# A change to a kernel

A Trainium2 kernel in Tile. Each change is traced through the code before it is run; then its result is given, and at the end why.

## The inputs

From the reference program:

~~~python
D_MODEL = 1024
BATCH = 1
SEQ = 512
DEPTH = 2
GRID_W = 64
Q_BLOCK = 128
ROPE_THETA = 10000.0
EPS = 1e-6
GQA_HEADS = 8
GQA_KV_HEADS = 2
GQA_GROUP = GQA_HEADS // GQA_KV_HEADS
GQA_HEAD_DIM = 64
GQA_WIDTH = GQA_HEADS * GQA_HEAD_DIM
GQA_KV_WIDTH = GQA_KV_HEADS * GQA_HEAD_DIM
MLA_HEADS = 8
MLA_Q_RANK = 256
MLA_KV_RANK = 128
MLA_NOPE_DIM = 64
MLA_ROPE_DIM = 32
MLA_V_DIM = 64
MLA_QK_DIM = MLA_NOPE_DIM + MLA_ROPE_DIM
MLA_WIDTH = MLA_HEADS * MLA_V_DIM
MIX_WIDTH = GQA_WIDTH + MLA_WIDTH
IN_SIZES = (GQA_WIDTH, GQA_KV_WIDTH, GQA_KV_WIDTH, MLA_Q_RANK, MLA_KV_RANK + MLA_ROPE_DIM)
IN_WIDTH = sum(IN_SIZES)
IN_OFFSETS = tuple(int(v) for v in np.cumsum(IN_SIZES)[:-1])
MEM_TOKENS = 256
MEM_HEADS = 4
MEM_HEAD_DIM = 128
MEM_WIDTH = MEM_HEADS * MEM_HEAD_DIM
N_EXPERTS = 16
EXPERT_FF = 512
EC_CAPACITY_FACTOR = 2
kernel_name = "hybrid_gqa_mla_memxattn_ecmoe_encoder"
_drawn_inputs = setup_inputs
def setup_inputs(seed: int = 0) -> dict:
    key = jax.random.key(seed)
    ks = iter(jax.random.split(key, 32))
    L = DEPTH
    def w(shape, fan_in):
        return jax.random.normal(next(ks), shape, jnp.float32) * fan_in ** -0.5
    def gain(shape):
        return 1.0 + 0.02 * jax.random.normal(next(ks), shape, jnp.float32)
    return {
        "x": jax.random.normal(next(ks), (BATCH, SEQ, D_MODEL), jnp.float32),
        "mem": jax.random.normal(next(ks), (BATCH, MEM_TOKENS, D_MODEL), jnp.float32),
        "ln_mix": gain((L, D_MODEL)),
        "w_in": w((L, D_MODEL, IN_WIDTH), D_MODEL),
        "gqa_q_norm": gain((L, GQA_HEAD_DIM)),
        "gqa_k_norm": gain((L, GQA_HEAD_DIM)),
        "mla_q_norm": gain((L, MLA_Q_RANK)),
        "mla_kv_norm": gain((L, MLA_KV_RANK)),
        "w_q_b": w((L, MLA_Q_RANK, MLA_HEADS * MLA_QK_DIM), MLA_Q_RANK),
        "w_kv_b": w((L, MLA_KV_RANK, MLA_HEADS * (MLA_NOPE_DIM + MLA_V_DIM)), MLA_KV_RANK),
        "out_norm_gqa": gain((L, GQA_WIDTH)),
        "out_norm_mla": gain((L, MLA_WIDTH)),
        "w_o": w((L, MIX_WIDTH, D_MODEL), MIX_WIDTH),
        "ln_mem": gain((L, D_MODEL)),
        "ln_mem_kv": gain((L, D_MODEL)),
        "w_mem_q": w((L, D_MODEL, MEM_WIDTH), D_MODEL),
        "w_mem_kv": w((L, D_MODEL, 2 * MEM_WIDTH), D_MODEL),
        "w_mem_o": w((L, MEM_WIDTH, D_MODEL), MEM_WIDTH),
        "ln_ffn": gain((L, D_MODEL)),
        "w_router": w((L, D_MODEL, N_EXPERTS), D_MODEL),
        "w_gate": w((L, N_EXPERTS, D_MODEL, EXPERT_FF), D_MODEL),
        "w_up": w((L, N_EXPERTS, D_MODEL, EXPERT_FF), D_MODEL),
        "w_down": w((L, N_EXPERTS, EXPERT_FF, D_MODEL), EXPERT_FF),
        "ln_final": gain((D_MODEL,)),
    }
def setup_inputs(seed=0):
    import zlib
    import numpy as np
    out = dict(_drawn_inputs(seed))
    spreads = {}
    factors = {'gqa_q_norm': 4.102,
     'gqa_k_norm': 3.811,
     'mla_q_norm': 3.646,
     'out_norm_gqa': 3.047,
     'out_norm_mla': 3.247,
     'ln_mem': 8.0,
     'ln_mem_kv': 8.0,
     'ln_ffn': 3.802,
     'ln_final': 2.922}
    for name, (base, spread) in spreads.items():
        noise = np.random.default_rng([zlib.crc32(name.encode()), seed]).standard_normal(out[name].shape)
        drawn = base * np.exp(spread * noise) if base else spread * noise
        out[name] = __import__('jax').numpy.asarray(drawn.astype(out[name].dtype))
    for name, factor in factors.items():
        out[name] = (out[name] * factor).astype(out[name].dtype)
    return out
~~~

## The kernel

This version passes the check below.

~~~python
from contextlib import ExitStack
import numpy as np
import concourse.bass as bass
import concourse.tile as tile
from concourse import mybir
from concourse._compat import with_exitstack
F32 = mybir.dt.float32
F32R = mybir.dt.float32r
AF = mybir.ActivationFunctionType
ALU = mybir.AluOpType
AX = mybir.AxisListType
PSUM = bass.MemoryType.PSUM
P = 128
D = 1024
S = 512
L = 2
NB = S // P
ND = D // P
EPS = 1e-6
NE = 16
CAP = 64
FF = 512
EW_KEEP = 2
EW_A = 20
EW_B = 8
P_BUFS = 5
B4 = 12
LA = 4
EARLY = [(1, 3), (2, 1), (2, 3), (3, 0), (3, 1), (3, 2)]
@with_exitstack
def kernel_body(ctx: ExitStack, tc: tile.TileContext, a: dict, out: bass.AP):
    nc = tc.nc
    const = ctx.enter_context(tc.tile_pool(name="const", bufs=1))
    ew = ctx.enter_context(tc.tile_pool(name="ew", bufs=EW_KEEP))
    ps = ctx.enter_context(tc.tile_pool(name="ps", bufs=8, space=PSUM))
    uid = [0]
    def nm(s):
        uid[0] += 1
        return f"{s}_{uid[0]}"
    def bank():
        return ps.tile([P, 512], F32, tag="ps", name=nm("ps"))
    x = const.tile([P, NB, D], F32, name="x")
    ident = const.tile([P, P], F32, name="ident")
    nc.sync.dma_start(ident, a["ident"])
    gains = const.tile([P, L, 43], F32, name="gains")
    nc.sync.dma_start(gains, a["gains"])
    xd = a["x"].rearrange("(b p) d -> p b d", p=P)
    nc.sync.dma_start(x[:, :, 0:512], xd[:, :, 0:512])
    mhalf = const.tile([P, 16], F32, name="mhalf")
    nc.gpsimd.memset(mhalf, -0.5)
    ones = const.tile([P, 1], F32, name="ones")
    nc.gpsimd.memset(ones, 1.0)
    qkg = const.tile([P, L, 128], F32, name="qkg")
    rope_m = const.tile([P, 2, NB, 32], F32, name="rope_m")
    wr = const.tile([P, L, ND, NE], F32, name="wr")
    iota = const.tile([P, CAP], F32, name="iota")
    ident_r = const.tile([P, P], F32R, name="ident_r")
    def late_constants():
        nc.sync.dma_start(qkg, a["qkg"])
        nc.sync.dma_start(rope_m, a["rope_m"])
        nc.sync.dma_start(wr, a["wr"])
        nc.sync.dma_start(iota, a["iota"])
        nc.vector.tensor_copy(ident_r, ident)
    G_MIX, G_MEM, G_MKV, G_FFN, G_CQ, G_CKV, G_OG, G_OM = 0, 8, 16, 24, 32, 34, 35, 39
    def gain(l, base, i):
        return gains[:, l, base + i:base + i + 1]
    def rstd(pool, ss, n, width, tag="rs", eps=EPS):
        v = pool.tile([P, n], F32, tag=tag + "v", name=nm("var"), bufs=2)
        nc.vector.tensor_scalar(v, ss, 1.0 / width, eps, op0=ALU.mult, op1=ALU.add)
        r = pool.tile([P, n], F32, tag=tag, name=nm("rstd"), bufs=2)
        nc.gpsimd.tensor_tensor(out=r, in0=v, in1=mhalf[:, :n], op=ALU.pow)
        return r
    def split(dst_hi, dst_lo, src, scale=1.0):
        if isinstance(scale, float) and scale == 1.0:
            nc.scalar.copy(dst_hi, src)
            nc.vector.tensor_tensor(out=dst_lo, in0=src, in1=dst_hi.bitcast(F32), op=ALU.subtract)
        else:
            nc.scalar.activation(dst_hi, src, AF.Copy, scale=scale)
            nc.vector.scalar_tensor_tensor(out=dst_lo, in0=src, scalar=scale, in1=dst_hi.bitcast(F32),
                                           op0=ALU.mult, op1=ALU.subtract)
    class Weights:
        def __init__(self, pool, chunks):
            self.pool, self.chunks, self.made, self.i = pool, chunks, [], 0
        def make(self, ahead):
            while len(self.made) < min(self.i + ahead, len(self.chunks)):
                src, nk, n = self.chunks[len(self.made)]
                raw = self.pool.tile([P, 2, 512], F32, tag="raw", name=nm("raw"), bufs=3)
                hi = self.pool.tile([P, 2, 512], F32R, tag="whi", name=nm("whi"), bufs=2)
                lo = self.pool.tile([P, 2, 512], F32R, tag="wlo", name=nm("wlo"), bufs=2)
                nc.sync.dma_start(raw[:, :nk, :n], src)
                split(hi[:, :nk, :n], lo[:, :nk, :n], raw[:, :nk, :n])
                self.made.append((hi, lo))
        def get(self):
            self.make(2)
            self.i += 1
            return self.made[self.i - 1]
    def mm3(o, lh, ll, rh, rl, start, stop):
        nc.tensor.matmul(o, lh, rh, start=start, stop=False)
        nc.tensor.matmul(o, ll, rh, start=False, stop=False)
        nc.tensor.matmul(o, lh, rl, start=False, stop=stop)
    def square_sum(ss, src, n, scale=1.0):
        j = const.tile([P, 512], mybir.dt.bfloat16, tag="junk", name=nm("junk"), bufs=1)
        nc.scalar.activation(j[:, :n], src, AF.Square, scale=scale, accum_out=ss)
    class Norm:
        def __init__(self, src):
            self.src = src
            self.ss = const.tile([P, NB, 2], F32, tag="nss", name=nm("nss"), bufs=3)
            self.v = const.tile([P, NB], F32, tag="nv", name=nm("nv"), bufs=3)
            self.r = const.tile([P, NB], F32, tag="nr", name=nm("nr"), bufs=3)
        def half(self, b, n):
            square_sum(self.ss[:, b, n:n + 1], self.src(b)[:, n * 512:(n + 1) * 512], 512)
        def rstd(self, b):
            ss, v = self.ss[:, b, :], self.v[:, b:b + 1]
            nc.vector.tensor_scalar(v, ss[:, 0:1], 1.0 / D, EPS, op0=ALU.mult, op1=ALU.add)
            nc.vector.scalar_tensor_tensor(out=v, in0=ss[:, 1:2], scalar=1.0 / D, in1=v, op0=ALU.mult, op1=ALU.add)
            nc.gpsimd.tensor_tensor(out=self.r[:, b:b + 1], in0=v, in1=mhalf[:, :1], op=ALU.pow)
            return self.r[:, b:b + 1]
        def apply(self, b, dst):
            nc.vector.tensor_scalar(dst, self.src(b), self.rstd(b), None, op0=ALU.mult)
    def x_norm():
        return Norm(lambda b: x[:, b, :])
    def softmax_exp(pool, s, n, groups=1, scale=None):
        m = pool.tile([P, groups], F32, tag="smm", name=nm("smm"), bufs=6)
        nc.vector.tensor_reduce(out=m, in_=s.rearrange("p (g n) -> p g n", g=groups), axis=AX.X, op=ALU.max, negate=True)
        if scale is not None:
            nc.vector.tensor_scalar(m, m, scale, None, op0=ALU.mult)
        p = pool.tile([P, 512], F32, tag="P", name=nm("P"), bufs=P_BUFS)
        z = pool.tile([P, groups], F32, tag="smz", name=nm("smz"), bufs=6)
        for g in range(groups):
            nc.scalar.activation(p[:, g * n:(g + 1) * n], s[:, g * n:(g + 1) * n], AF.Exp,
                                 bias=m[:, g:g + 1], scale=1.0 if scale is None else scale,
                                 accum_out=z[:, g:g + 1])
        return p, z
    def softmax_div(pool, p, z, n, groups=1):
        rz = pool.tile([P, groups], F32, tag="smr", name=nm("smr"), bufs=6)
        nc.vector.reciprocal(out=rz, in_=z)
        for g in range(groups):
            pg = p[:, g * n:(g + 1) * n]
            nc.vector.tensor_scalar(pg, pg, rz[:, g:g + 1], None, op0=ALU.mult)
    ks2 = [[2 * i, 2 * i + 1] for i in range(4)]
    for l in range(L):
        core_s, mix_s = ExitStack(), ExitStack()
        cp = core_s.enter_context(tc.tile_pool(name=f"core{l}", bufs=1, reuse_waits="tile"))
        ap = mix_s.enter_context(tc.tile_pool(name=f"mix{l}", bufs=1, reuse_waits="tile"))
        def b4(shape, dt, n):
            return cp.tile(shape, dt, tag="b4", name=nm(n), bufs=B4)
        chunks = []
        for w, n in (("w_in_a", 384), ("w_in_b", 384), ("w_in_c", 416)):
            chunks += [(a[w][l, i], 2, n) for i in range(4)]
        chunks += [(a["w_q_b"][l, g], 2, 384) for g in range(2)]
        for g in range(2):
            chunks += [(a["w_o"][l, g, n, i], 2, 512) for n in range(2) for i in range(2)]
        for w in ("w_mem_k", "w_mem_v", "w_mem_q"):
            chunks += [(a[w][l, i], 2, 512) for i in range(4)]
        chunks += [(a["w_mem_o"][l, n, i], 2, 512) for n in range(2) for i in range(2)]
        W = Weights(cp, chunks)
        def gemm_tok(his, los, ks, n, post=()):
            acc = [bank() for _ in range(NB)]
            nk = sum(len(k) for k in ks)
            for ci, kk in enumerate(ks):
                wh, wl = W.get()
                for b in range(NB):
                    bs = slice(b * P, (b + 1) * P)
                    for j, k in enumerate(kk):
                        mm3(acc[b][:, :n], his[k][:, bs], los[k][:, bs], wh[:, j, :n], wl[:, j, :n], k == 0, k == nk - 1)
                    if (ci, b) in post:
                        post[ci, b]()
            return acc
        def transposed(xn, nblk, base, kper):
            his, los = [], []
            for d in range(ND):
                if d % kper == 0:
                    th = b4([P, kper, nblk * P], F32R, "hTh")
                    tl = b4([P, kper, nblk * P], F32R, "hTl")
                pt = bank()
                for b in range(nblk):
                    nc.tensor.transpose(pt[:, b * P:(b + 1) * P], xn(b)[:, d * P:(d + 1) * P], ident)
                split(th[:, d % kper, :], tl[:, d % kper, :], pt[:, :nblk * P], gain(l, base, d))
                his.append(th[:, d % kper, :])
                los.append(tl[:, d % kper, :])
            return his, los
        def x_transposed(base):
            return transposed(lambda b: x[:, b, :], NB, base, 2)
        W.make(1)
        if l == 0:
            nc.sync.dma_start(x[:, :, 512:1024], xd[:, :, 512:1024])
        W.make(2)
        his, los = x_transposed(G_MIX)
        mix_norm, ev = x_norm(), ap.tile([P, NB], F32, tag="ev", name=nm("ev"))
        def mix_rstd():
            for b in range(NB):
                for n in range(2):
                    mix_norm.half(b, n)
                mix_norm.rstd(b)
            nc.vector.tensor_scalar(ev, mix_norm.v, EPS, None, op0=ALU.mult)
        tabs = {}
        def rope_tables():
            if l == 0:
                late_constants()
            rope_g = ap.tile([P, 2, NB, 64], F32, tag="rope", name=nm("rope_g"))
            nc.sync.dma_start(rope_g, a["rope_g"])
            for nme, goff, sc in (("q", 0, 0.125), ("k", 64, 1.0)):
                g1 = ap.tile([P, 64], F32, tag="g1" + nme, name=nm("g1"))
                nc.gpsimd.tensor_scalar(g1, qkg[:, l, goff:goff + 64], sc, None, op0=ALU.mult)
                tcos = ap.tile([P, NB, 64], F32, tag="tc" + nme, name=nm("tc"))
                tsin = ap.tile([P, NB, 64], F32, tag="ts" + nme, name=nm("ts"))
                nc.gpsimd.tensor_tensor(out=tcos, in0=rope_g[:, 0], in1=g1.unsqueeze(1).broadcast_to([P, NB, 64]),
                                        op=ALU.mult)
                for hf in range(2):
                    o = slice(hf * 32, hf * 32 + 32)
                    i = slice(32 - hf * 32, 64 - hf * 32)
                    nc.gpsimd.tensor_tensor(out=tsin[:, :, o], in0=rope_g[:, 1, :, o],
                                            in1=g1[:, i].unsqueeze(1).broadcast_to([P, NB, 32]), op=ALU.mult)
                tabs[nme] = (tcos, tsin)
        qk = ap.tile([P, NB, 768], F32, tag="u12", name=nm("qk"))
        vg = ap.tile([P, NB, 128], F32, tag="vg", name=nm("vg"))
        cq = ap.tile([P, NB, 416], F32, tag="cq", name=nm("cq"))
        def rope_heads(pt, b, dst, nh, tab):
            w = nh * 64
            pt = pt[:, :w]
            j = ap.tile([P, 384], F32, tag="rsq", name=nm("rsq"))
            nc.scalar.square(j[:, :w], pt)
            ss = ap.tile([P, 8], F32, tag="rss", name=nm("rss"), bufs=2)
            nc.vector.tensor_reduce(out=ss[:, :nh], in_=j[:, :w].rearrange("p (h d) -> p h d", d=64), axis=AX.X,
                                    op=ALU.add)
            r = rstd(ap, ss[:, :nh], nh, 64, tag=f"rr{nh}", eps=ev[:, b:b + 1])
            tcos, tsin = tab
            pv = pt.rearrange("p (h d) -> p h d", d=64)
            t1 = ap.tile([P, 384], F32, tag="rt1", name=nm("rt1"), bufs=2)
            t1v = t1[:, :w].rearrange("p (h d) -> p h d", d=64)
            nc.vector.tensor_tensor(out=t1v, in0=pv, in1=tcos[:, b:b + 1, :].broadcast_to([P, nh, 64]), op=ALU.mult)
            t2 = ap.tile([P, 384], F32, tag="rt2", name=nm("rt2"), bufs=2)
            t2v = t2[:, :w].rearrange("p (h d) -> p h d", d=64)
            for hf in range(2):
                o = slice(hf * 32, hf * 32 + 32)
                i = slice(32 - hf * 32, 64 - hf * 32)
                nc.vector.tensor_tensor(out=t2v[:, :, o], in0=pv[:, :, i],
                                        in1=tsin[:, b:b + 1, o].broadcast_to([P, nh, 32]), op=ALU.mult)
            nc.gpsimd.tensor_tensor(out=t1[:, :w], in0=t1[:, :w], in1=t2[:, :w], op=ALU.add)
            for d in dst:
                nc.vector.tensor_tensor(out=d, in0=t1v, in1=r.unsqueeze(2).broadcast_to([P, nh, 64]), op=ALU.mult)
        def q_cols(b, h0, nh):
            return [qk[:, b, h0 * 64:(h0 + nh) * 64].rearrange("p (h d) -> p h d", d=64)]
        acc_a = gemm_tok(his, los, ks2, 384, post={(0, 3): lambda: (rope_tables(), mix_rstd())})
        def evac_a(b):
            kc = qk[:, b, 512:768].rearrange("p (h r d) -> p h r d", h=2, r=2)
            rope_heads(acc_a[b][:, 0:128], b, [kc[:, :, r, :] for r in range(2)], 2, tabs["k"])
            rope_heads(acc_a[b][:, 256:384], b, q_cols(b, 0, 2), 2, tabs["q"])
            nc.scalar.activation(vg[:, b, :], acc_a[b][:, 128:256], AF.Copy, scale=mix_norm.r[:, b:b + 1])
        acc_b = gemm_tok(his, los, ks2, 384, post={(0, b): lambda b=b: evac_a(b) for b in range(NB)})
        def evac_b(b):
            rope_heads(acc_b[b], b, q_cols(b, 2, 6), 6, tabs["q"])
        class Unit:
            pass
        def stage_a(u):
            u.p, u.z = softmax_exp(cp, u.pair.score(u.r, u.qb), S)
        def stage_a2(u):
            softmax_div(cp, u.p, u.z, S)
        def stage_b(u):
            if u.w % 4 == 0:
                u.pair.pt = [b4([P, NB, 256], F32, "PT") for _ in range(2)]
            u.pt = u.pair.pt
            pt = bank()
            for tb in range(NB):
                nc.tensor.transpose(pt[:, tb * P:(tb + 1) * P], u.p[:, tb * P:(tb + 1) * P], ident)
            qs = slice(u.qb % 2 * P, u.qb % 2 * P + P)
            nc.scalar.copy(u.pt[u.r][:, :, qs], pt.rearrange("p (t q) -> p t q", t=NB))
        def stage_c(u):
            if u.w % 4 != 3:
                return
            if u.w == 3:
                u.pair.o = bank()
            o = u.pair.o
            qs = slice((u.w // 4) * 256, (u.w // 4) * 256 + 256)
            for tb in range(NB):
                for r in range(2):
                    nc.tensor.matmul(o[r * 64:r * 64 + 64, qs], u.pair.v(r, tb), u.pt[r][:, tb, :],
                                     start=tb == 0, stop=tb == NB - 1)
            if u.w == 7:
                u.pair.grp.add(o)
        class Group:
            def __init__(self, gbase, norm=None):
                self.gbase, self.norm, self.h, self.l, self.sq = gbase, norm, [], [], None
            def add(self, o):
                t = b4([P, 2, S], F32R, "oT")
                split(t[:, 0, :], t[:, 1, :], o, gain(l, self.gbase, len(self.h)))
                self.h.append(t[:, 0, :])
                self.l.append(t[:, 1, :])
                s2 = ap.tile([P, S], F32, tag="osq", name=nm("osq"), bufs=2)
                nc.scalar.square(s2, o)
                if self.sq is None:
                    self.sq = s2
                else:
                    nc.gpsimd.tensor_tensor(out=self.sq, in0=self.sq, in1=s2, op=ALU.add)
            def block(self, n, b):
                if b == 0:
                    self.w = [W.get() for _ in range(2)]
                acc = bank()
                bs = slice(b * P, (b + 1) * P)
                for k in range(4):
                    wh, wl = self.w[k // 2]
                    mm3(acc, self.h[k][:, bs], self.l[k][:, bs], wh[:, k % 2, :], wl[:, k % 2, :], k == 0, k == 3)
                if n == 0 and b == 0:
                    pss = bank()
                    for i in range(NB):
                        nc.tensor.matmul(pss[:, i:i + 1], self.sq[:, i * P:(i + 1) * P], ones[:, 0:1], start=True,
                                         stop=True)
                    self.r = rstd(ap, pss[:, 0:NB], NB, 512, tag="ro")
                xs = x[:, b, n * 512:(n + 1) * 512]
                nc.vector.scalar_tensor_tensor(out=xs, in0=acc, scalar=self.r[:, b:b + 1], in1=xs,
                                               op0=ALU.mult, op1=ALU.add)
                if self.norm is not None:
                    self.norm.half(b, n)
            def pieces(self):
                return [lambda n=n, b=b: self.block(n, b) for n in range(2) for b in range(NB)]
        class Pair:
            pass
        st = {}
        msc = float(96 ** -0.5)
        grp_g = Group(G_OG)
        mem_norm = x_norm()
        grp_m = Group(G_OM, mem_norm)
        def prep_kk():
            kk = ap.tile([P, 2, 2, S], F32R, tag="k8", name=nm("kk"), bufs=2)
            st["kk"] = kk
            for h in range(2):
                pk = bank()
                for b in range(NB):
                    nc.tensor.transpose(pk[:, b * P:(b + 1) * P], qk[:, b, 512 + h * P:512 + h * P + P], ident)
                split(kk[:, h, 0, :], kk[:, h, 1, :], pk)
        def prep_q(hp):
            pq = bank()
            for b in range(NB):
                nc.tensor.transpose(pq[:, b * P:(b + 1) * P], qk[:, b, hp * P:(hp + 1) * P], ident)
            t = ap.tile([P, 2, S], F32R, tag="qm4", name=nm("qs"), bufs=4)
            for r in range(2):
                split(t[r * 64:r * 64 + 64, r, :], t[64 - r * 64:128 - r * 64, r, :], pq[r * 64:r * 64 + 64, :])
            st["q", hp] = t
        def pair_g(hp):
            pr = Pair()
            t, kk, kvh = st["q", hp], st["kk"], hp // 2
            def score(r, qb):
                s = bank()
                for i in range(2):
                    nc.tensor.matmul(s, t[:, r, qb * P:(qb + 1) * P], kk[:, kvh, i, :], start=i == 0, stop=i == 1)
                return s
            pr.score, pr.v, pr.grp = score, (lambda r, tb: vg[:, tb, kvh * 64:kvh * 64 + 64]), grp_g
            return pr
        def kr_rows():
            km = ap.tile([P, 2, 2, S], F32R, tag="k8", name=nm("km"), bufs=2)
            pt = bank()
            for b in range(NB):
                nc.tensor.transpose(pt[:96, b * P:(b + 1) * P], cq[:, b, 320:416], ident)
            for i in range(2):
                split(km[64:96, i, 0, :], km[64:96, i, 1, :], pt[64:96, :])
            st.setdefault("km", []).append(km)
        def mla_t():
            st["cqh"], st["cql"] = [], []
            for d in range(2):
                pt = bank()
                for b in range(NB):
                    nc.tensor.transpose(pt[:, b * P:(b + 1) * P], cq[:, b, d * P:(d + 1) * P], ident)
                t = b4([P, 2, S], F32R, "cqT")
                split(t[:, 0, :], t[:, 1, :], pt, gain(l, G_CQ, d))
                st["cqh"].append(t[:, 0, :])
                st["cql"].append(t[:, 1, :])
            ckvT = b4([P, 2, S], F32R, "ckvT")
            pt = bank()
            for b in range(NB):
                nc.tensor.transpose(pt[:, b * P:(b + 1) * P], cq[:, b, 256:384], ident)
            split(ckvT[:, 0, :], ckvT[:, 1, :], pt, gain(l, G_CKV, 0))
            st["ckvT"] = ckvT
        def mla_q(g, b):
            if g == 0 and b == 0:
                st["qm"] = ap.tile([P, NB, 8, 96], F32, tag="u12", name=nm("qm"))
            qm = st["qm"]
            if b == 0:
                st["wq"] = W.get()
            wh, wl = st["wq"]
            acc = bank()
            bs = slice(b * P, (b + 1) * P)
            for k in range(2):
                mm3(acc[:, :384], st["cqh"][k][:, bs], st["cql"][k][:, bs], wh[:, k, :384], wl[:, k, :384], k == 0, k == 1)
            av = acc[:, 0:384].rearrange("p (h d) -> p h d", d=96)
            dst = qm[:, b, g * 4:g * 4 + 4, :]
            rq = st["rq"][:, b:b + 1]
            nc.scalar.activation(dst[:, :, 0:64], av[:, :, 0:64], AF.Copy, scale=rq)
            t1 = ap.tile([P, 4, 32], F32, tag="mt1", name=nm("mt1"), bufs=2)
            t2 = ap.tile([P, 4, 32], F32, tag="mt2", name=nm("mt2"), bufs=2)
            for d, i, c in ((t1, av[:, :, 64:96], rope_m[:, 0, b:b + 1, :]),
                            (t2[:, :, 0:16], av[:, :, 80:96], rope_m[:, 1, b:b + 1, 0:16]),
                            (t2[:, :, 16:32], av[:, :, 64:80], rope_m[:, 1, b:b + 1, 16:32])):
                nc.vector.scalar_tensor_tensor(out=d, in0=i, scalar=rq, in1=c.broadcast_to([P, 4, c.shape[-1]]),
                                               op0=ALU.mult, op1=ALU.mult)
            nc.gpsimd.tensor_tensor(out=dst[:, :, 64:96], in0=t1, in1=t2, op=ALU.add)
        def mla_kv_load():
            st["kvraw"] = b4([P, 2, 512], F32, "kvraw")
            nc.sync.dma_start(st["kvraw"], a["w_kv_b"][l])
        def mla_kv():
            wkh = b4([P, 2, 512], F32R, "wk")
            wvh = b4([P, 2, 512], F32R, "wv")
            raw = st["kvraw"]
            split(wkh[:, 0, :], wkh[:, 1, :], raw[:, 0, :])
            split(wvh[:, 0, :], wvh[:, 1, :], raw[:, 1, :])
            st["wkh"], st["wvh"] = wkh, wvh
            st["vm"] = ap.tile([P, NB, 512], F32, tag="vm", name=nm("vm"))
        def mla_v(b):
            acc = bank()
            bs = slice(b * P, (b + 1) * P)
            ckvT, wvh, vm = st["ckvT"], st["wvh"], st["vm"]
            mm3(acc, ckvT[:, 0, bs], ckvT[:, 1, bs], wvh[:, 0, :], wvh[:, 1, :], True, True)
            nc.scalar.copy(vm[:, b, :], acc)
        def prep_mk(hp):
            km, wkh, ckvT = st["km"][hp % 2], st["wkh"], st["ckvT"]
            pk = bank()
            hs = slice(hp * P, hp * P + P)
            mm3(pk, wkh[:, 0, hs], wkh[:, 1, hs], ckvT[:, 0, :], ckvT[:, 1, :], True, True)
            for i in range(2):
                split(km[0:64, i, 0, :], km[0:64, i, 1, :], pk[i * 64:i * 64 + 64, :])
        def prep_mq(h):
            qm = st["qm"]
            pq = bank()
            for b in range(NB):
                nc.tensor.transpose(pq[:96, b * P:(b + 1) * P], qm[:, b, h, :], ident)
            t = ap.tile([P, 2, S], F32R, tag="qm4", name=nm("qmT"), bufs=4)
            split(t[:96, 0, :], t[:96, 1, :], pq[:96, :], msc)
            st["qm", h] = t
        def pair_m(hp):
            pr = Pair()
            ts = [st["qm", 2 * hp + r] for r in range(2)]
            km, vm = st["km"][hp % 2], st["vm"]
            def score(r, qb):
                s = bank()
                bs = slice(qb * P, (qb + 1) * P)
                mm3(s, ts[r][:96, 0, bs], ts[r][:96, 1, bs], km[:96, r, 0, :], km[:96, r, 1, :], True, True)
                return s
            pr.score, pr.grp = score, grp_m
            pr.v = lambda r, tb: vm[:, tb, (2 * hp + r) * 64:(2 * hp + r) * 64 + 64]
            return pr
        hooks = {}
        def at(i, f):
            hooks.setdefault(i, []).append(f)
        at(0, prep_kk)
        for hp in range(4):
            at(max(0, 8 * hp - 2), lambda hp=hp: prep_q(hp))
        at(8, mla_kv_load)
        at(14, mla_t)
        at(15, kr_rows)
        at(16, mla_kv)
        for i in range(4):
            at(17 + i, lambda i=i: mla_v(i))
        for i in range(8):
            at(23 + i, lambda i=i: mla_q(i // 4, i % 4))
        at(33, kr_rows)
        for hp in range(4):
            at(29 + 8 * hp if hp else 31, lambda hp=hp: prep_mk(hp))
            for r in range(2):
                at(30 + r + 8 * hp if hp else 31, lambda h=2 * hp + r: prep_mq(h))
        for i, f in enumerate(grp_g.pieces()):
            at(40 + 2 * i if i < 5 else 60 + 2 * i, f)
        mem_in = {}
        def mem_prelude():
            mn = [b4([P, D], F32, "mn") for _ in range(2)]
            norm = Norm(lambda b: mn[b])
            for b in range(2):
                nc.sync.dma_start(mn[b], a["mem"][:, b, :])
            for b in range(2):
                for n in range(2):
                    norm.half(b, n)
                norm.apply(b, mn[b])
            mem_in["n"] = mn
        class Stream:
            def __init__(self, makers, hooks):
                self.makers, self.hooks, self.units, self.t = makers, hooks, [], 0
                self.n = 8 * len(makers)
            def step(self):
                t, n, units = self.t, self.n, self.units
                self.t += 1
                for f in self.hooks.get(t, ()):
                    f()
                if t < n:
                    if t % 8 == 0:
                        self.cur = self.makers[t // 8]()
                    u = Unit()
                    u.pair, u.w = self.cur, t % 8
                    u.r, u.qb = u.w % 2, u.w // 2
                    units.append(u)
                    stage_a(u)
                if 0 <= t - 1 < n:
                    stage_a2(units[t - 1])
                if 0 <= t - LA < n:
                    stage_b(units[t - LA])
                if 0 <= t - LA - 1 < n:
                    stage_c(units[t - LA - 1])
            def finish(self):
                last = max(self.n + LA, max(self.hooks))
                while self.t <= last:
                    self.step()
        stream = Stream([lambda hp=hp: pair_g(hp) for hp in range(4)] + [lambda hp=hp: pair_m(hp) for hp in range(4)],
                        hooks)
        post = {(0, b): lambda b=b: evac_b(b) for b in range(NB)}
        for cb in EARLY:
            post[cb] = stream.step
        acc = gemm_tok(his, los, ks2, 416, post=post)
        css = ap.tile([P, 2, NB], F32, tag="css", name=nm("css"))
        for b in range(NB):
            r = mix_norm.r[:, b:b + 1]
            nc.scalar.activation(cq[:, b, :], acc[b][:, 0:416], AF.Copy, scale=r)
        def mla_sums(b):
            for i, sl in enumerate((slice(0, 256), slice(256, 384))):
                j = ap.tile([P, 256], F32, tag="cjunk", name=nm("cjunk"))
                c = cq[:, b, sl]
                nc.vector.scalar_tensor_tensor(out=j[:, :c.shape[-1]], in0=c, scalar=1.0, in1=c, op0=ALU.mult,
                                               op1=ALU.mult, accum_out=css[:, i, b:b + 1])
        def mla_norm():
            st["rq"] = rstd(ap, css[:, 0, :], NB, 256, tag="rcq")
            rkv = rstd(ap, css[:, 1, :], NB, 128, tag="rckv")
            kt1 = ap.tile([P, NB, 32], F32, tag="kt1", name=nm("kt1"))
            kt2 = ap.tile([P, NB, 32], F32, tag="kt2", name=nm("kt2"))
            kr = cq[:, :, 384:416]
            nc.gpsimd.tensor_tensor(out=kt1, in0=kr, in1=rope_m[:, 0], op=ALU.mult)
            nc.gpsimd.tensor_tensor(out=kt2[:, :, 0:16], in0=kr[:, :, 16:32], in1=rope_m[:, 1, :, 0:16], op=ALU.mult)
            nc.gpsimd.tensor_tensor(out=kt2[:, :, 16:32], in0=kr[:, :, 0:16], in1=rope_m[:, 1, :, 16:32], op=ALU.mult)
            nc.gpsimd.tensor_tensor(out=kr, in0=kt1, in1=kt2, op=ALU.add)
            for b in range(NB):
                nc.vector.tensor_scalar(cq[:, b, 256:384], cq[:, b, 256:384], rkv[:, b:b + 1], None, op0=ALU.mult)
        for b in range(NB):
            hooks.setdefault(len(EARLY) + 1 + b, []).append(lambda b=b: mla_sums(b))
        hooks[len(EARLY) + NB].append(mla_norm)
        at(62, mem_prelude)
        stream.finish()
        for f in grp_m.pieces():
            f()
        mix_s.close()
        mn = mem_in["n"]
        mh, ml = transposed(lambda b: mn[b], 2, G_MKV, 4)
        kT = b4([P, 4, 256], F32, "kT")
        vv = b4([P, 2, 512], F32, "vv")
        acc = [bank() for _ in range(4)]
        for i in range(4):
            wh, wl = W.get()
            for h in range(4):
                for j in range(2):
                    k = 2 * i + j
                    hs = slice(h * P, (h + 1) * P)
                    mm3(acc[h][:, :256], wh[:, j, hs], wl[:, j, hs], mh[k], ml[k], k == 0, k == 7)
        for h in range(4):
            nc.scalar.copy(kT[:, h, :], acc[h][:, :256])
        acc = [bank() for _ in range(2)]
        for i in range(4):
            wh, wl = W.get()
            for m in range(2):
                for j in range(2):
                    k = 2 * i + j
                    ms = slice(m * P, (m + 1) * P)
                    mm3(acc[m], mh[k][:, ms], ml[k][:, ms], wh[:, j, :], wl[:, j, :], k == 0, k == 7)
        for m in range(2):
            nc.scalar.copy(vv[:, m, :], acc[m])
        his, los = x_transposed(G_MEM)
        for b in range(NB):
            mem_norm.rstd(b)
        acc = [bank() for _ in range(4)]
        for i in range(4):
            wh, wl = W.get()
            for h in range(4):
                for j in range(2):
                    k = 2 * i + j
                    hs = slice(h * P, (h + 1) * P)
                    mm3(acc[h], wh[:, j, hs], wl[:, j, hs], his[k], los[k], k == 0, k == 7)
        qT = []
        for h in range(4):
            if h % 2 == 0:
                t = b4([P, 2, S], F32, "qT")
            nc.scalar.activation(t[:, h % 2, :], acc[h], AF.Copy, scale=float(128 ** -0.5))
            qT.append(t[:, h % 2, :])
        oh, ol = [], []
        units = [(hp, qb) for hp in range(2) for qb in range(NB)]
        probs = {}
        pts = {}
        la = 4
        for i in range(len(units) + la):
            if i < len(units):
                hp, qb = units[i]
                s = bank()
                bs = slice(qb * P, (qb + 1) * P)
                for r in range(2):
                    nc.tensor.matmul(s[:, r * 256:r * 256 + 256], qT[2 * hp + r][:, bs], kT[:, 2 * hp + r, :],
                                     start=True, stop=True)
                probs[i] = softmax_exp(cp, s, 256, groups=2, scale=mem_norm.r[:, qb:qb + 1])
            if 0 <= i - 1 < len(units):
                softmax_div(cp, *probs[i - 1], 256, groups=2)
            if i - la < 0:
                continue
            hp, qb = units[i - la]
            if qb == 0:
                pts = [b4([P, 2, S], F32, "PTm") for _ in range(2)]
            p, _ = probs.pop(i - la)
            bs = slice(qb * P, (qb + 1) * P)
            pt = bank()
            for j in range(4):
                nc.tensor.transpose(pt[:, j * P:(j + 1) * P], p[:, j * P:(j + 1) * P], ident)
            nc.scalar.copy(pts[0][:, :, bs], pt[:, 0:256].rearrange("p (m q) -> p m q", m=2))
            nc.vector.tensor_copy(pts[1][:, :, bs], pt[:, 256:512].rearrange("p (m q) -> p m q", m=2))
            if qb == NB - 1:
                for r in range(2):
                    o = bank()
                    for m in range(2):
                        nc.tensor.matmul(o, vv[:, m, (2 * hp + r) * P:(2 * hp + r + 1) * P], pts[r][:, m, :],
                                         start=m == 0, stop=m == 1)
                    t = b4([P, 2, S], F32R, "oTm")
                    split(t[:, 0, :], t[:, 1, :], o)
                    oh.append(t[:, 0, :])
                    ol.append(t[:, 1, :])
        ffn_norm = x_norm()
        wrg = cp.tile([P, ND, NE], F32, tag="wrg", name=nm("wrg"))
        nc.gpsimd.tensor_tensor(out=wrg, in0=wr[:, l],
                                in1=gains[:, l, G_FFN:G_FFN + 8].unsqueeze(2).broadcast_to([P, ND, NE]), op=ALU.mult)
        plg = {}
        lg = const.tile([P, NB, NE], F32, tag="lg", name=nm("lg"))
        wo = {}
        def out_block(n, b):
            if b == 0:
                wo[n] = [W.get() for _ in range(2)]
            acc = bank()
            bs = slice(b * P, (b + 1) * P)
            for k in range(4):
                wh, wl = wo[n][k // 2]
                mm3(acc, oh[k][:, bs], ol[k][:, bs], wh[:, k % 2, :], wl[:, k % 2, :], k == 0, k == 3)
            xs = x[:, b, n * 512:(n + 1) * 512]
            nc.vector.tensor_tensor(out=xs, in0=acc, in1=xs, op=ALU.add)
            ffn_norm.half(b, n)
            if n == 1:
                ffn_norm.rstd(b)
        ht = {}
        def features(n, b):
            if n == 0:
                ht[b] = b4([P, ND, P], F32, "rht")
            pt = bank()
            for i in range(4):
                d = n * 4 + i
                nc.tensor.transpose(pt[:, i * P:(i + 1) * P], x[:, b, d * P:(d + 1) * P], ident)
            src = pt.rearrange("p (d t) -> p d t", d=4)
            nc.scalar.copy(ht[b][:, n * 4:n * 4 + 2, :], src[:, 0:2])
            nc.vector.tensor_copy(ht[b][:, n * 4 + 2:n * 4 + 4, :], src[:, 2:4])
        def logits(n, b):
            if n == 0:
                plg[b] = bank()
            for d in range(n * 4, n * 4 + 4):
                nc.tensor.matmul(plg[b][:, 0:NE], ht[b][:, d, :], wrg[:, d, :], start=d == 0, stop=d == ND - 1)
        def scaled(b):
            nc.vector.tensor_scalar(lg[:, b, :], plg[b][:, 0:NE], ffn_norm.r[:, b:b + 1], None, op0=ALU.mult)
        order = [(n, b) for n in range(2) for b in range(NB)]
        for i in range(len(order) + 3):
            if i < len(order):
                out_block(*order[i])
            if 0 <= i - 1 < len(order):
                features(*order[i - 1])
            if 0 <= i - 2 < len(order):
                logits(*order[i - 2])
            if i - 3 >= NB:
                scaled(i - 3 - NB)
        core_s.close()
        moe = ExitStack()
        mp = moe.enter_context(tc.tile_pool(name=f"moe{l}", bufs=1, reuse_waits="tile"))
        ewa = moe.enter_context(tc.tile_pool(name=f"ewa{l}", bufs=EW_A, side="right", reuse_waits="tile"))
        xh = mp.tile([P, NB, D], F32R, name=nm("xh"))
        xl = mp.tile([P, NB, D], F32R, name=nm("xl"))
        aff = mp.tile([P, NB, NE], F32, name=nm("aff"))
        affr = mp.tile([P, NB, NE, 2], F32, name=nm("affr"))
        pos = mp.tile([P, 4, NB, 4], F32, name=nm("pos"))
        ewb = moe.enter_context(tc.tile_pool(name=f"ewb{l}", bufs=EW_B, reuse_waits="tile"))
        rsb = ffn_norm.r.unsqueeze(2).broadcast_to([P, NB, NE])
        mxl = mp.tile([P, NB], F32, name=nm("mxl"))
        nc.vector.tensor_reduce(out=mxl, in_=lg, axis=AX.X, op=ALU.max)
        nc.vector.tensor_tensor(out=aff, in0=lg, in1=mxl.unsqueeze(2).broadcast_to([P, NB, NE]), op=ALU.subtract)
        nc.scalar.activation(aff, aff, AF.Exp)
        zl = mp.tile([P, NB], F32, name=nm("zl"))
        nc.vector.tensor_reduce(out=zl, in_=aff, axis=AX.X, op=ALU.add)
        rzl = mp.tile([P, NB], F32, name=nm("rzl"))
        nc.vector.reciprocal(out=rzl, in_=zl)
        nc.vector.tensor_tensor(out=aff, in0=aff, in1=rzl.unsqueeze(2).broadcast_to([P, NB, NE]), op=ALU.mult)
        pT = bank()
        for b in range(NB):
            nc.tensor.transpose(pT[:NE, b * P:(b + 1) * P], aff[:, b, :], ident)
        for b in range(NB):
            nc.scalar.copy(xh[:, b, :], x[:, b, :])
            nc.gpsimd.tensor_tensor(out=xl[:, b, :], in0=x[:, b, :], in1=xh[:, b, :].bitcast(F32), op=ALU.subtract)
        nc.gpsimd.tensor_tensor(out=affr[:, :, :, 0], in0=aff, in1=rsb, op=ALU.mult)
        nc.gpsimd.tensor_copy(affr[:, :, :, 1], rsb)
        wk = mp.tile([NE, S], F32, tag="sg", name=nm("wk"))
        m8 = mp.tile([NE, CAP], F32, name=nm("m8"))
        for i in range(CAP // 8):
            src = wk if i else pT[:NE, :]
            nc.vector.max(out=m8[:, 8 * i:8 * i + 8], in_=src)
            nc.vector.match_replace(out=wk, in_to_replace=m8[:, 8 * i:8 * i + 8], in_values=src, imm_value=-1.0)
        mk = wk
        nc.vector.tensor_scalar(mk, wk, -0.5, None, op0=ALU.is_le)
        cs = mp.tile([NE, S], F32, tag="hT", name=nm("cs"))
        nc.vector.tensor_tensor_scan(out=cs, data0=ones[:NE, :].broadcast_to([NE, S]), data1=mk, initial=0.0,
                                     op0=ALU.mult, op1=ALU.add)
        nc.vector.tensor_tensor(out=cs, in0=cs, in1=mk, op=ALU.mult)
        pp = bank()
        for b in range(NB):
            nc.tensor.transpose(pp[:, b * NE:(b + 1) * NE], cs[:, b * P:(b + 1) * P], ident[:NE, :NE])
        nc.vector.tensor_copy(pos, pp[:, 0:NB * NE].rearrange("p (b g e) -> p g b e", g=4, e=4))
        ring = [(ew, "ew", EW_KEEP)] * EW_KEEP + [(ewa, "ew", EW_A)] * EW_A + [(ewb, "ew", EW_B)] * EW_B
        once = [(mp, "y", 2)] * 2 + [(mp, "xg", 3)]
        slots = ring + once + ring * (12 * NE // len(ring))
        def chunk(e, c):
            pool, tag, bufs = slots.pop(0)
            t = pool.tile([P, 1024], F32, tag=tag, name=nm("ew"), bufs=bufs)
            nc.sync.dma_start(t, a["moe"][l, e, c])
            return t
        class Experts:
            pass
        def gather(g):
            oh = mp.tile([P, NB, 256], F32R, tag="oh", name=nm("oh"), bufs=1)
            nc.vector.tensor_tensor(
                out=oh.rearrange("p b (e s) -> p (b e) s", s=CAP),
                in0=pos[:, g].rearrange("p b e -> p (b e)").unsqueeze(2).broadcast_to([P, 16, CAP]),
                in1=iota.unsqueeze(1).broadcast_to([P, 16, CAP]), op=ALU.is_equal)
            prs = [Experts() for _ in range(2)]
            for i, e in enumerate(prs):
                e.p = 2 * g + i
                e.xg = mp.tile([P, ND, P], F32, tag="xg", name=nm("xg"), bufs=3)
            def fill(d):
                pg = bank()
                for b in range(NB):
                    nc.tensor.matmul(pg[:, :256], xh[:, b, d * P:(d + 1) * P], oh[:, b, :], start=b == 0, stop=False)
                    nc.tensor.matmul(pg[:, :256], xl[:, b, d * P:(d + 1) * P], oh[:, b, :], start=False,
                                     stop=b == NB - 1)
                for i, e in enumerate(prs):
                    nc.scalar.activation(e.xg[:, d, :], pg[:, i * P:i * P + P], AF.Copy, scale=gain(l, G_FFN, d))
            for i, e in enumerate(prs):
                e.oh = oh[:, :, i * P:i * P + P]
                e.fill = [lambda d=d: fill(d) for d in range(ND)] if i == 0 else []
            return prs
        def select(e):
            pS = bank()
            pSr = pS.bitcast(F32R)
            for b in range(NB):
                nc.tensor.transpose(pSr[:, b * P:(b + 1) * P], e.oh[:, b, :], ident_r)
            e.sel = mp.tile([P, S], F32R, tag="sel", name=nm("sel"), bufs=2)
            nc.scalar.copy(e.sel, pS)
            pgt = bank()
            for b in range(NB):
                nc.tensor.matmul(pgt[:, 0:4], e.oh[:, b, :].bitcast(F32),
                                 affr[:, b, 2 * e.p:2 * e.p + 2, :].rearrange("p e c -> p (e c)"),
                                 start=b == 0, stop=b == NB - 1)
            e.gt = mp.tile([P, 2], F32, tag="gt", name=nm("gt"), bufs=2)
            nc.vector.tensor_copy(e.gt[0:64, :], pgt[0:64, 0:2])
            nc.vector.tensor_copy(e.gt[64:128, :], pgt[64:128, 2:4])
        def up_half(e, acc, w, kc):
            for j in range(4):
                k = kc * 4 + j
                if j % 2 == 0:
                    ch = [chunk(2 * e.p + i, w * 4 + k // 2) for i in range(2)]
                while e.fill and len(e.fill) > ND - 3 - k:
                    e.fill.pop(0)()
                for i in range(2):
                    nc.tensor.matmul(acc[i * 64:i * 64 + 64, :], e.xg[:, k, i * 64:i * 64 + 64],
                                     ch[i][:, j % 2 * 512:j % 2 * 512 + 512], start=k == 0, stop=k == 7)
        def hid_t(e):
            pH = bank()
            for f in range(4):
                nc.tensor.transpose(pH[:, f * P:(f + 1) * P], e.hid[:, f * P:(f + 1) * P], ident)
            e.hT = mp.tile([P, 4, P], F32, tag="hT", name=nm("hT"), bufs=1)
            nc.scalar.copy(e.hT, pH.rearrange("p (f s) -> p f s", f=4))
        def down(e):
            py = [bank() for _ in range(2)]
            for f in range(4):
                ch = [chunk(2 * e.p + i, 8 + f) for i in range(2)]
                for n in range(2):
                    for i in range(2):
                        nc.tensor.matmul(py[n][i * 64:i * 64 + 64, :], e.hT[:, f, i * 64:i * 64 + 64],
                                         ch[i][:, n * 512:n * 512 + 512], start=f == 0, stop=f == 3)
            e.y = []
            for n in range(2):
                t = mp.tile([P, 2, 512], F32R, tag="y", name=nm("y"), bufs=2)
                split(t[:, 0, :], t[:, 1, :], py[n])
                e.y.append((t[:, 0, :], t[:, 1, :]))
        def scatter(e):
            for n in range(2):
                ns = slice(n * 512, n * 512 + 512)
                for b in range(NB):
                    o = bank()
                    sl = e.sel[:, b * P:(b + 1) * P]
                    for i in range(2):
                        nc.tensor.matmul(o, sl, e.y[n][i], start=i == 0, stop=i == 1)
                    nc.vector.tensor_tensor(out=x[:, b, ns], in0=o, in1=x[:, b, ns], op=ALU.add)
                    if l == L - 1 and e.p == NE // 2 - 1:
                        last_norm.half(b, n)
        last_norm = x_norm()
        prev = None
        for g in range(4):
            for e in gather(g):
                ag = bank()
                up_half(e, ag, 0, 0)
                if prev is not None:
                    hid_t(prev)
                up_half(e, ag, 0, 1)
                if prev is not None:
                    down(prev)
                select(e)
                au = bank()
                up_half(e, au, 1, 0)
                if prev is not None:
                    scatter(prev)
                up_half(e, au, 1, 1)
                sg = mp.tile([P, FF], F32, tag="sg", name=nm("sg"), bufs=1)
                nc.scalar.activation(sg, ag, AF.Silu, scale=e.gt[:, 1:2])
                nc.vector.scalar_tensor_tensor(out=sg, in0=au, scalar=e.gt[:, 0:1], in1=sg, op0=ALU.mult, op1=ALU.mult)
                e.hid = sg
                prev = e
        hid_t(prev)
        down(prev)
        scatter(prev)
        moe.close()
    fp = ctx.enter_context(tc.tile_pool(name="fin", bufs=1))
    lnf = fp.tile([P, D], F32, name="lnf")
    nc.sync.dma_start(lnf, a["lnf"])
    for b in range(NB):
        r = last_norm.rstd(b)
        o = fp.tile([P, D], F32, tag="fo", name=nm("fo"), bufs=4)
        nc.vector.scalar_tensor_tensor(out=o, in0=x[:, b, :], scalar=r, in1=lnf, op0=ALU.mult, op1=ALU.mult)
        nc.sync.dma_start(out[b * P:(b + 1) * P, :], o)
def _rope_tables(rot):
    axis = rot // 2
    row = np.repeat(np.arange(S // 64, dtype=np.float32), 64)
    col = np.tile(np.arange(64, dtype=np.float32), S // 64)
    inv = np.float32(10000.0) ** (-np.arange(0, axis, 2, dtype=np.float32) / np.float32(axis))
    ang = np.concatenate([row[:, None] * inv[None, :], col[:, None] * inv[None, :]], axis=-1).astype(np.float32)
    c, s = np.cos(ang), np.sin(ang)
    t = np.stack([np.concatenate([c, c], -1), np.concatenate([-s, s], -1)])
    return np.ascontiguousarray(t.reshape(2, NB, P, rot).transpose(2, 0, 1, 3)).astype(np.float32)
def _layout(i):
    def kchunk(w, nk):
        l, k, n = w.shape
        return np.ascontiguousarray(w.reshape(l, k // (P * nk), nk, P, n).transpose(0, 1, 3, 2, 4))
    def cols(g):
        return g.reshape(L, -1, P)
    a = {}
    a["x"] = np.ascontiguousarray(i["x"].reshape(S, D))
    a["mem"] = np.ascontiguousarray(i["mem"].reshape(2, P, D).transpose(1, 0, 2))
    g = np.concatenate([cols(i[n]) for n in ("ln_mix", "ln_mem", "ln_mem_kv", "ln_ffn", "mla_q_norm", "mla_kv_norm",
                                             "out_norm_gqa", "out_norm_mla")], axis=1)
    a["gains"] = np.ascontiguousarray(g.transpose(2, 0, 1))
    qk = np.concatenate([i["gqa_q_norm"], i["gqa_k_norm"]], axis=1)
    a["qkg"] = np.ascontiguousarray(np.broadcast_to(qk[None], (P, L, 128)))
    a["lnf"] = np.ascontiguousarray(np.broadcast_to(i["ln_final"][None], (P, D)))
    a["wr"] = np.ascontiguousarray(i["w_router"].reshape(L, ND, P, NE).transpose(2, 0, 1, 3))
    a["rope_g"] = _rope_tables(64)
    a["rope_m"] = _rope_tables(32)
    a["iota"] = np.ascontiguousarray(np.broadcast_to(np.arange(1, CAP + 1, dtype=np.float32)[None], (P, CAP)))
    a["ident"] = np.eye(P, dtype=np.float32)
    w = i["w_in"]
    a["w_in_a"] = kchunk(np.concatenate([w[:, :, 512:768], w[:, :, 0:128]], axis=2), 2)
    a["w_in_b"] = kchunk(w[:, :, 128:512], 2)
    a["w_in_c"] = kchunk(w[:, :, 768:1184], 2)
    a["w_q_b"] = np.concatenate([kchunk(i["w_q_b"][:, :, g * 384:g * 384 + 384], 2) for g in range(2)], axis=1)
    kv = i["w_kv_b"].reshape(L, P, 8, 2, 64)
    a["w_kv_b"] = np.ascontiguousarray(kv.transpose(0, 1, 3, 2, 4).reshape(L, P, 2, 512))
    wo = i["w_o"].reshape(L, 2, 2, 2, P, 2, 512)
    a["w_o"] = np.ascontiguousarray(wo.transpose(0, 1, 5, 2, 4, 3, 6))
    a["w_mem_q"] = kchunk(i["w_mem_q"], 2)
    a["w_mem_k"] = kchunk(i["w_mem_kv"][:, :, 0:512], 2)
    a["w_mem_v"] = kchunk(i["w_mem_kv"][:, :, 512:1024], 2)
    wm = i["w_mem_o"].reshape(L, 2, 2, P, 2, 512)
    a["w_mem_o"] = np.ascontiguousarray(wm.transpose(0, 4, 1, 3, 2, 5))
    moe = np.empty((L, NE, 12, P, 1024), np.float32)
    for n, name in enumerate(("w_gate", "w_up")):
        m = i[name].reshape(L, NE, 4, 2, P, FF).transpose(0, 1, 2, 4, 3, 5)
        moe[:, :, 4 * n:4 * n + 4] = m.reshape(L, NE, 4, P, 1024)
    moe[:, :, 8:12] = i["w_down"].reshape(L, NE, 4, P, D)
    a["moe"] = moe
    return a
def kernel(**inputs):
    import concourse.bacc as bacc
    from concourse.bass_utils import run_bass_kernel_spmd
    arrays = _layout({k: np.asarray(v) for k, v in inputs.items()})
    nc = bacc.Bacc("TRN2", target_bir_lowering=False, num_devices=1)
    aps = {k: nc.dram_tensor(k, v.shape, mybir.dt.from_np(v.dtype), kind="ExternalInput").ap()
           for k, v in arrays.items()}
    out = nc.dram_tensor("out", (S, D), F32, kind="ExternalOutput").ap()
    with tile.TileContext(nc) as tc:
        kernel_body(tc, aps, out)
    r = run_bass_kernel_spmd(nc, [arrays], core_ids=[0])
    return r.results[0]["out"].reshape(1, S, D)
~~~

## The check

Each version is built for the chip and then run in the instruction-level simulator with its race detector on. The run must end, and the outputs must be finite and agree with the reference within bounds. A version can fail by a data race, a semaphore race, a deadlock, NaN or inf, wrong values, a read of memory that it has not written, or a refusal by the build. The simulator fills memory that was never written with NaN and refuses most reads of bytes that still belong to an earlier tile. Tile gives a tile its slot at its first write; tiles of one tag take their slots in the order in which the code first writes them, while other ready work may be reordered; a deadlock over slots is found when the kernel is built.

## Change 1, to the kernel above

~~~diff
--- before.py
+++ after.py
@@ -26,6 +26,7 @@
 P_BUFS = 5
 B4 = 12
 LA = 4
+EVAC = [(0, 1), (0, 3), (1, 1), (1, 3)]
 EARLY = [(1, 3), (2, 1), (2, 3), (3, 0), (3, 1), (3, 2)]
 @with_exitstack
 def kernel_body(ctx: ExitStack, tc: tile.TileContext, a: dict, out: bass.AP):
@@ -247,7 +248,7 @@
             rope_heads(acc_a[b][:, 0:128], b, [kc[:, :, r, :] for r in range(2)], 2, tabs["k"])
             rope_heads(acc_a[b][:, 256:384], b, q_cols(b, 0, 2), 2, tabs["q"])
             nc.scalar.activation(vg[:, b, :], acc_a[b][:, 128:256], AF.Copy, scale=mix_norm.r[:, b:b + 1])
-        acc_b = gemm_tok(his, los, ks2, 384, post={(0, b): lambda b=b: evac_a(b) for b in range(NB)})
+        acc_b = gemm_tok(his, los, ks2, 384, post={cb: lambda b=b: evac_a(b) for b, cb in enumerate(EVAC)})
         def evac_b(b):
             rope_heads(acc_b[b], b, q_cols(b, 2, 6), 6, tabs["q"])
         class Unit:
@@ -498,7 +499,7 @@
                     self.step()
         stream = Stream([lambda hp=hp: pair_g(hp) for hp in range(4)] + [lambda hp=hp: pair_m(hp) for hp in range(4)],
                         hooks)
-        post = {(0, b): lambda b=b: evac_b(b) for b in range(NB)}
+        post = {cb: lambda b=b: evac_b(b) for b, cb in enumerate(EVAC)}
         for cb in EARLY:
             post[cb] = stream.step
         acc = gemm_tok(his, los, ks2, 416, post=post)
~~~

### Trace

1. The diff, hunk by hunk.
 - Hunk 1 adds the module constant `EVAC = [(0, 1), (0, 3), (1, 1), (1, 3)]`, beside `EARLY = [(1, 3), (2, 1), (2, 3), (3, 0), (3, 1), (3, 2)]`.
 - Hunk 2 rekeys the `evac_a(b)` callbacks in the second `gemm_tok`. They read banks `acc_a[b]` and write `qk[:, b, 0:128]`, `qk[:, b, 512:768]` and `vg[:, b, :]`.
 - Hunk 3 rekeys the `evac_b(b)` callbacks in the third `gemm_tok`. They read `acc_b[b]` and write `qk[:, b, 128:512]`. The loop over `EARLY` then adds `stream.step` to the same dict.

2. Callback firing. `gemm_tok` tests `if (ci, b) in post: post[ci, b]()`, with `ci` 0..3 from `ks2` and `b` 0..3. Every key of `EVAC` is in that range. `enumerate(EVAC)` gives `b=0 -> (0,1)`, `b=1 -> (0,3)`, `b=2 -> (1,1)`, `b=3 -> (1,3)`, and `lambda b=b` binds each value at creation.

3. Hunk 2, data. Are the tables ready? `rope_tables()` and `mix_rstd()` run at (0,3) of the first `gemm_tok`, before any `evac_a`. Nothing else is put in this dict, so all four `evac_a` calls are issued, the last at (1,3). They cover `qk` columns 0:128 and 512:768 and `vg` for blocks 0..3.

4. Hunk 2, banks. `acc_a` holds 4 banks and `acc_b` takes the other 4 of `bufs=8` at its (0,0)..(0,3) matmuls. Neither `evac_a` nor `rope_heads` calls `bank()`, so later evacuation asks for no ninth bank. `acc_a[3]` is freed by callback (1,3) of the second gemm, ahead of the third gemm's first writes. No cycle over slots arises.

5. Weight slots. `whi` and `wlo` have 2 buffers, and `W.get()` makes the current chunk and the next one. Neither evacuation calls `W.get()`, so the chunk order is unchanged.

6. Hunk 3, dict contents by hand. After the comprehension: `(0,1): evac_b(0)`, `(0,3): evac_b(1)`, `(1,1): evac_b(2)`, `(1,3): evac_b(3)`. Then `for cb in EARLY: post[cb] = stream.step`. The first trip has `cb = (1,3)`, a key already present. The assignment replaces `evac_b(3)`. The other five keys, (2,1), (2,3), (3,0), (3,1), (3,2), are new. The final dict has 9 entries: three evacuations and six steps. The old keys (0,0)..(0,3) were disjoint from `EARLY`.

7. Does another line evacuate `acc_b[3]`? `evac_b` is named only in this dict, and `acc_b` only inside `evac_b`. `q_cols(b, 2, 6)`, which is columns 128:512, is written nowhere else. `evac_a` writes `q_cols(b, 0, 2)` and the k columns. So `qk[:, 3, 128:512]`, 384 floats per partition, has no writer in layer 0.

8. First reader of those bytes. Step t=0 runs at (1,3): `prep_kk` reads columns 512:768 and `prep_q(0)` reads 0:128, both written for all four blocks. Units 0..5 of the six early steps all belong to pair 0, with `t = st["q", 0]`, so they are sound. In `stream.finish()`, t=6 runs `prep_q(1)` through `at(max(0, 8 * hp - 2), ...)`. For b=3 it issues `nc.tensor.transpose(pq[:, 384:512], qk[:, 3, 128:256], ident)`. That source was never written.

9. Could the bytes hold something else? `qk` is the first tile of tag `u12` in pool `mix0`, which is opened in layer 0 beside `core0`. No earlier pool has been closed over that area, and `qk` is a single tile with its slot already taken by `evac_a`. The slot belongs to `qk`, and this part of it is fresh memory, filled with NaN. No race is involved, since there is no missing order, only a missing write.

10. Consequence past the read. If the run went on, `split` would carry the NaN into `st["q", 1]`, then the scores for `qb=3`, `Exp`, and the output. `prep_q(2)` and `prep_q(3)` read columns 256:512 of block 3 in the same way.

11. Could something fail sooner? At the first step the third gemm's `acc` holds 4 banks. `acc_b[0..2]` are released by their evacuations, and `acc_b[3]` has its matmuls as its only accessors, so it is released after them. `prep_kk`, `prep_q(0)` and the score therefore get banks, and a build deadlock does not follow. Shapes and engines are those of the same calls, so no new operand needs a legality check.

12. Weighing. The lost `evac_b(3)` is certain on every schedule, because the dict is settled in Python. The first symptom is the transpose in `prep_q(1)` reading never-written `qk[:, 3, 128:256]`. NaN in the output would be the later face of the same fault. The forecast is a failure as a read of unwritten memory, with a NaN report as the nearest alternative.

Verdict before the run: it reads memory that it has not written, or goes out of bounds (chance of passing: 2 in 100).

### Result

The version produced NaN or inf.

~~~text
NonfiniteError: ps_198_868 has 8192 nan elements, 25%
~~~

## Trying a fix

Steps 6 and 8 found it. The message's 8192 NaN elements equal 64 × 128; its 25% matches a `split` input `pq[r * 64:r * 64 + 64, :]`, 64 × 512, with columns 384:512 NaN. So `ps_198_868` is likely `pq` of `prep_q(1)`. Key (1, 3) must run both callbacks.

~~~diff
--- before.py
+++ after.py
@@ -502,5 +502,5 @@
         post = {cb: lambda b=b: evac_b(b) for b, cb in enumerate(EVAC)}
         for cb in EARLY:
-            post[cb] = stream.step
+            post[cb] = lambda f=post.get(cb): (f and f(), stream.step())
         acc = gemm_tok(his, los, ks2, 416, post=post)
         css = ap.tile([P, 2, NB], F32, tag="css", name=nm("css"))
~~~

At (1, 3) `evac_b(3)` now runs before step 0, so `qk[:, 3, 128:512]` is written before `prep_q(1)` to `prep_q(3)` read it. The default argument keeps each earlier callback. Step 0 asks for four banks while `acc` holds four; all four `acc_b` banks have their readers issued by then, so each can be released. Both hunks stay spread out, and the remaining risk is an unseen slot order. Chance of passing: 94 in 100.

The patched version passed the check.

The pass confirms that running `evac_b(3)` and then `stream.step` under `(1, 3)` closes the fault, with no deadlock or later failure in the simulator; the patched version was not run on a chip. It is a cure: the missing writer is issued again. All `EVAC` keys and all six early steps stay, so no part of the change is given up. The dict of hunk 2 has no second filler and needs no mending. That the bank is `pq` of `prep_q(1)` stays likely, since no run names it.

## Why change 1 failed

The rule comes from the code: a Python dict keeps one value per key, so a second loop that assigns a key drops the callback stored there, and no later pass of Tile can restore an instruction that was never issued. Before the change, the `(0, b)` keys of `evac_b` were disjoint from `EARLY`, and that alone protected the four callbacks. On a chip the transpose would read whatever SBUF held, giving wrong queries.

The trace in hindsight. The forecast of a failure was right, and the cause is the one traced. The kind named in the verdict was not the one reported: the message reports NaN in PSUM rather than an unwritten read, which step 12 had as its nearest alternative. Step 6 decided it, by listing the dict after both loops; steps 7 and 8 hold as well.

Step 12 is false in "The first symptom is the transpose in `prep_q(1)` reading never-written". No report came on a read of `qk`; it came on a `ps` tile, which fits the read in `split`.

The failing run shows that no deadlock or refusal came earlier, as step 11 argued. The patched version keeps the `EVAC` timing of `evac_a` and `evac_b`, so steps 3 to 5 stand in the simulator.

To carry over. When callbacks are rekeyed in a dict that a second loop also fills, intersect the two key sets by hand, and for every overwritten callback find which bytes lose their only writer.
